# A change to a kernel

A Trainium2 kernel in raw Bass. Each change is traced through the code before it is run; then its result is given, and at the end why.

## The inputs

From the reference program:

~~~python
D_MODEL = 1024
BATCH = 1
SEQ = 256
DEPTH = 2
N_MIXERS = 2
N_LRU = (DEPTH + 1) // 2
N_FOX = DEPTH // 2
D_RNN = D_MODEL
LRU_BLOCKS = 16
LRU_BLOCK_DIM = D_RNN // LRU_BLOCKS
CONV_WIDTH = 4
LRU_C = 8.0
N_HEADS = 16
HEAD_DIM = D_MODEL // N_HEADS
Q_BLOCK = 128
D_FF = 4 * D_MODEL
EPS = 1e-6
NEG_INF = -1e30
DEPTH_2 = 1
SB_WIDTH = D_MODEL // 2
SB_HEAD_DIM = 64
SB_HEADS = SB_WIDTH // SB_HEAD_DIM
SB_BLOCK = 128
HGRN_WIDTH = D_MODEL // 2
HGRN_HEAD_DIM = 128
HGRN_HEADS = HGRN_WIDTH // HGRN_HEAD_DIM
HGRN_CHUNK = 64
N_EXPERTS = 32
TOP_K = 4
D_FF_2 = D_MODEL
SWIGLU_ALPHA = 1.702
SWIGLU_LIMIT = 7.0
EXPERT_BLOCK = 128
DEEPNORM_ALPHA = (2 * DEPTH_2) ** 0.25
DEEPNORM_BETA = (8 * DEPTH_2) ** -0.25
LN_EPS = 1e-5
RMS_EPS = 1e-6
IN_SPLITS = (SB_WIDTH, SB_WIDTH, SB_WIDTH, HGRN_WIDTH, HGRN_WIDTH, HGRN_WIDTH, HGRN_WIDTH, D_MODEL, D_MODEL)
IN_WIDTH = sum(IN_SPLITS)
_drawn_inputs = setup_inputs
def setup_inputs(seed=0):
    out = dict(first_inputs(seed))
    for name, value in second_inputs(seed + 1).items():
        if name != "x":
            out[name + "_2"] = value
    return out
def setup_inputs(seed=0):
    import zlib
    import numpy as np
    out = dict(_drawn_inputs(seed))
    spreads = {}
    factors = {'mix_norm': 3.349,
     'lru_b_r': 3.881,
     'lru_b_i': 2.952,
     'fox_q_gain': 8.0,
     'fox_k_gain': 7.45,
     'hgrn_lb_logits_2': 28.173,
     'hgrn_norm_g_2': 29.556,
     'router_b_2': 16.643,
     'expert_b_up_2': 26.175,
     'expert_b_down_2': 8.0,
     'ln2_b_2': 2.738}
    for name, (base, spread) in spreads.items():
        noise = np.random.default_rng([zlib.crc32(name.encode()), seed]).standard_normal(out[name].shape)
        drawn = base * np.exp(spread * noise) if base else spread * noise
        out[name] = __import__('jax').numpy.asarray(drawn.astype(out[name].dtype))
    for name, factor in factors.items():
        out[name] = (out[name] * factor).astype(out[name].dtype)
    return out
~~~

## The kernel

This version passes the check below. Parts that the changes do not touch are left out, as marked.

~~~python
from contextlib import ExitStack
import concourse.bass as bass
import concourse.mybir as mybir
F32 = mybir.dt.float32
F32R = mybir.dt.float32r
I32 = mybir.dt.int32
U32 = mybir.dt.uint32
ALU = mybir.AluOpType
ACT = mybir.ActivationFunctionType
AX = mybir.AxisListType
P = 128
T = 256
TT = T // P
D = 1024
KD = D // P
NH, HD = 16, 64
SBH, SBW = 8, 512
HGH, HGD, HGW = 4, 128, 512
# ... lines 19 to 25 stand in the diff
LN_EPS = 1e-5
NEG = -1e30
KEEP12 = -4096
ALPHA = 2.0 ** 0.25
SWIGLU_ALPHA, SWIGLU_LIMIT = 1.702, 7.0
LEVELS = 7
GRIFFIN, MLP, FOX, HYBRID, PANELS = 0, (6, 30), 22, 46, 61
class Steps:
    def __init__(self, sem):
        self.sem, self.n = sem, 0
    def step(self):
        self.n += 1
        return self.sem, 1
    def last(self):
        return self.sem, self.n
# ... lines 41 to 47 stand in the diff
        self.const_built, self.cols_T, self.cols_ready = sem("const_built"), sem("cols_transposed"), sem("cols_ready")
        self.squared, self.variance, self.rooted = sem("squared"), sem("variance_ready"), sem("rooted")
        self.normed, self.normed_T, self.hT_ready = sem("normed"), sem("normed_transposed"), sem("hT_ready")
        self.out_first, self.x_updated = sem("out_first_tile_done"), sem("x_updated")
# ... lines 52 to 82 left out
        self.moe_zeroed, self.moe_const = sem("moe_zeroed"), sem("moe_const")
        self.ln_var, self.ln_root, self.ln_done = sem("ln_variance"), sem("ln_rooted"), sem("ln_done")
        self.logits, self.top, self.top_exp = sem("logits_done"), sem("top_negated"), sem("top_exp")
        self.chosen, self.placed, self.counted = sem("chosen"), sem("placed"), sem("counted")
# ... lines 87 to 91 left out
        self.up_done, self.u_taken = sem("up_done"), sem("up_read")
        self.glu_made, self.sig_done, self.activated = sem("glu_made"), sem("sig_done"), sem("activated")
        self.act_T, self.act_copied = sem("act_T"), sem("act_copied")
        self.down_done, self.y_copied = sem("down_done"), sem("y_copied")
        self.gated_T, self.scatter_copied = sem("gated_T"), sem("scatter_copied")
        self.scattered, self.summed = sem("scattered"), sem("summed")
        self.lin_made = sem("lin_made")
        self.extra_pe, self.extra_dve, self.extra_act = sem("extra_pe"), sem("extra_dve"), sem("extra_act")
def flat(t):
    return t.rearrange("p a b -> p (a b)")
class Kernel:
    def __init__(self, nc, ctx, a, out):
        self.nc, self.ctx, self.a, self.out = nc, ctx, a, out
        self.s = Events(nc, ctx)
# ... lines 106 to 112 stand in the diff
        self.hT = self.sb("hT", [P, KD, T])
        self.rms_stats = self.sb("rms_stats", [P, 4, TT])
        self.rows = self.sb("param_rows", [P, P])
        self.ident = self.sb("ident", [P, P])
        self.ones = self.sb("ones", [P, P])
# ... lines 118 to 128 stand in the diff
            "q_gain": 104, "k_gain": 105}
    def col(self, name, n, skip=0):
        at = self.COLS[name] + skip
        return self.cols[:, at:at + n]
SMALL_LOADS = 12
def setup_pool(k):
    G, s, pool = k.nc.gpsimd, k.s, k.pool
    G.memset(k.rows[:], 0.0).then_inc(s.const_built, 1)
# ... lines 137 to 139 left out
    G.affine_select(out=k.ident[:], in_=k.ident[:], compare_op=ALU.not_equal, fill=1.0, base=0,
                    pattern=[[-1, P]], channel_multiplier=1).then_inc(s.const_built, 1)
    G.affine_select(out=k.before[:], in_=k.ones[:], compare_op=ALU.is_gt, fill=0.0, base=0,
                    pattern=[[1, P]], channel_multiplier=-1).then_inc(s.const_built, 1)
    G.affine_select(out=k.after_[:], in_=k.ones[:], compare_op=ALU.is_gt, fill=0.0, base=0,
                    pattern=[[-1, P]], channel_multiplier=1).then_inc(s.const_built, 1)
def setup_act(k):
    A, s, a, rows = k.nc.scalar, k.s, k.a, k.rows
    for tt in range(TT):
        A.dma_start(k.x[:, tt, :], a["x"][0, tt * P:(tt + 1) * P, :]).then_inc(s.x_loaded, 16)
    A.wait_ge(s.const_built, 1)
    A.dma_start(rows[0:16, :], a["mix_norm"].rearrange("l (c p) -> (l c) p", p=P)).then_inc(s.small, 16)
    A.dma_start(rows[16:32, :], a["mlp_norm"].rearrange("l (c p) -> (l c) p", p=P)).then_inc(s.small, 16)
    A.dma_start(rows[32:64, :], a["lru_conv_w"][0].rearrange("l (c p) -> (l c) p", p=P)).then_inc(s.small, 16)
    A.dma_start(rows[64:72, :], a["lru_conv_b"][0].rearrange("(c p) -> c p", p=P)).then_inc(s.small, 16)
    A.dma_start(rows[72:80, :], a["lru_b_r"][0].rearrange("(c n) p -> c (n p)", n=2)).then_inc(s.small, 16)
    A.dma_start(rows[80:88, :], a["lru_b_i"][0].rearrange("(c n) p -> c (n p)", n=2)).then_inc(s.small, 16)
    A.dma_start(rows[88:96, :], a["lru_lambda"][0].rearrange("(c p) -> c p", p=P)).then_inc(s.small, 16)
    A.dma_start(rows[96:104, :], a["hgrn_lb_logits_2"].rearrange("l (c p) -> (l c) p", p=P)).then_inc(s.small, 16)
    for i, name in enumerate(("fox_q_gain", "fox_k_gain")):
        for half in range(2):
            A.dma_start(rows[104 + i:105 + i, half * HD:(half + 1) * HD], a[name]).then_inc(s.small, 16)
def setup_pe(k):
    M, s = k.nc.tensor, k.s
    M.wait_ge(s.const_built, 4)
    M.wait_ge(s.small, 16 * SMALL_LOADS)
    M.transpose(k.psB[0][:, 0, 0:P], k.rows[:], k.ident[:]).then_inc(s.cols_T, 1)
def setup_dve(k):
    V, s = k.nc.vector, k.s
# ... lines 169 to 171 left out
def weights_sp(k):
    S, s, a = k.nc.sync, k.s, k.a
    cols = lambda w, j: (w[:, j * 512:(j + 1) * 512].rearrange("(k p) n -> p k n", p=P), KD)
    rows = lambda w, j: (w[j * 512:(j + 1) * 512, :].rearrange("(k p) n -> p k n", p=P), 4)
# ... lines 176 to 181 left out
    sources += mlp(0) + [cols(fox_in, j) for j in range(6)] + [rows(fox_out, j) for j in range(2)] + mlp(1)
    sources += [cols(hy_in, j) for j in range(11)]
    sources += [rows(a["w_branch_sb_2"][0], 0), rows(a["w_branch_hgrn_2"][0], 0), rows(hy_out, 0), rows(hy_out, 1)]
    S.wait_ge(s.x_loaded, 16 * TT)
    S.wait_ge(s.small, 16 * SMALL_LOADS)
    for p, (source, parts) in enumerate(sources):
        if p >= RING:
            S.wait_ge(s.consumed, p - RING + 1)
        S.dma_start(k.panel(p, parts), source).then_inc(s.panel_in[p % RING], 16)
def arrived(k, p):
    return k.s.panel_in[p % RING], 16 * (p // RING + 1)
GROUPS = ((range(2),), (range(1), range(1, 2)), (range(2),), (range(1), range(1, 2)))
GROUP_OF = (0, 1, 3, 4)
# ... lines 195 to 201 stand in the diff
        for tt in tiles:
            A.wait_ge(*x_ready(k, r, tt))
            A.activation(xn[:, tt, :], k.x[:, tt, :], ACT.Square, accum_out=st[:, 0, tt:tt + 1]).then_inc(s.squared, 1)
        at = slice(tiles[0], tiles[-1] + 1)
        A.wait_ge(s.variance, GROUP_OF[r] + g + 1)
        A.activation(st[:, 2, at], st[:, 1, at], ACT.Sqrt).then_inc(s.rooted, 1)
def newton_rsqrt(V, dve, ms, y, t):
# ... lines 209 to 212 left out
    V.tensor_scalar(t, t, -0.5, 1.5, ALU.mult, ALU.add).then_inc(*dve.step())
# ... lines 214 to 216 left out
def rms_dve(k, r, gain):
    V, s, dve, st, xn = k.nc.vector, k.s, k.dve, k.rms_stats, xn_of(k)
    for g, tiles in enumerate(GROUPS[r]):
        at = slice(tiles[0], tiles[-1] + 1)
        ms, y, t = st[:, 1, at], st[:, 2, at], st[:, 3, at]
        V.wait_ge(s.squared, 2 * r + tiles[-1] + 1)
        V.tensor_scalar(ms, st[:, 0, at], 1.0 / D, EPS, ALU.mult, ALU.add).then_inc(s.variance, 1)
# ... lines 224 to 227 left out
        for tt in tiles:
            V.wait_ge(*x_ready(k, r, tt))
            V.tensor_scalar(xn[:, tt, :], k.x[:, tt, :], st[:, 2, tt:tt + 1], None, ALU.mult).then_inc(s.normed, 1)
        for tt in tiles:
# ... lines 232 to 236 left out
def rms_pe(k, r):
    M, s, xn = k.nc.tensor, k.s, xn_of(k)
    for tt in range(TT):
        ps = flat(k.psB[tt][:]).rearrange("p (k t) -> p k t", t=P)
        M.wait_ge(s.normed, 2 * r + tt + 1)
# ... lines 242 to 247 left out
def project_T(k, p, ps):
    M, w, out = k.nc.tensor, k.panel(p, KD), by_four(ps)
# ... lines 250 to 253 left out
    last.then_inc(k.s.consumed, 1)
def project_nat(k, p, ps):
    M, w = k.nc.tensor, k.panel(p, KD)
    M.wait_ge(*arrived(k, p))
    for tt in range(TT):
        for c in range(KD):
            last = M.matmul(ps[:, tt, :], k.hT[:, c, tt * P:(tt + 1) * P], w[:, c, :], start=(c == 0), stop=(c == KD - 1))
    last.then_inc(k.s.consumed, 1)
def accumulate_nat(k, p, aT, first, last):
    M, s, w = k.nc.tensor, k.s, k.panel(p, 4)
# ... lines 264 to 267 left out
    for c, tt in steps:
        for half in range(2):
# ... lines 270 to 273 left out
    mm.then_inc(s.consumed, 1)
def add_to_x_dve(k, first, p, n):
    V, s = k.nc.vector, k.s
    for tt in range(TT):
        if tt == 0:
            V.wait_ge(s.out_first, first)
        else:
            V.wait_ge(s.consumed, p + 1)
        V.tensor_tensor(k.x[:, tt, :], k.x[:, tt, :], flat(k.psA[:, 2 * tt:2 * tt + 2, :]), ALU.add).then_inc(s.x_updated, 1)
class GriffinTiles:
    def __init__(self, k, c):
        sb = lambda n, shape: k.sb(n, shape, ctx=c)
# ... lines 286 to 296 left out
    G, s = k.nc.gpsimd, k.s
# ... lines 298 to 300 left out
    M, s = k.nc.tensor, k.s
# ... lines 302 to 324 left out
    A, s, a, act = k.nc.scalar, k.s, k.a, k.act
# ... lines 326 to 328 left out
        for half in range(2):
# ... lines 330 to 335 left out
    A.activation(u, u, ACT.Exp, scale=-1.0).then_inc(s.lam_exp, 1)
    for j in range(2):
        h4 = slice(4 * j, 4 * j + 4)
        for n, (ps, to, bias) in enumerate(((g.r_ps, g.ra, "b_r"), (g.i_ps, g.ib, "b_i"))):
# ... lines 340 to 353 left out
    V, s, dve = k.nc.vector, k.s, k.dve
# ... lines 355 to 366 left out
    for odd in (13, 11, 9, 7, 5, 3, 1):
# ... lines 368 to 438 left out
def mlp_dve(k, layer, t):
    V, s = k.nc.vector, k.s
    hT = k.hT[:].rearrange("p k t -> p (k t)")
# ... lines 442 to 446 left out
        to = lambda v: v.rearrange("p (a b) -> p a b", b=view.shape[2])
# ... lines 448 to 455 left out
    def activation(j):
        n = 8 * layer + j
        V.wait_ge(s.a_high, n + 1)
        if j >= 2:
            V.wait_ge(s.part_done, 32 * layer + 8 * (j // 2))
        V.tensor_tensor(t.a[j % 2][1][:], t.sq[j % 2][:], t.a[j % 2][0][:].bitcast(F32), ALU.subtract).then_inc(s.a_low, 1)
# ... lines 462 to 473 left out
    for tt in range(TT):
        V.tensor_copy(k.x[:, tt, :], flat(k.psA[:, 2 * tt:2 * tt + 2, :])).then_inc(s.x_updated, 1)
def mlp_act(k, layer, t):
    A, s = k.nc.scalar, k.s
    hT = k.hT[:].rearrange("p k t -> p (k t)")
# ... lines 479 to 490 left out
        to = t.w[i % 2][0][:].rearrange("p (a b) -> p a b", b=view.shape[2])
        A.activation(to, view, ACT.Copy).then_inc(s.w_high, 1)
    def activation(j):
        n = 8 * layer + j
        A.wait_ge(s.part_done, 32 * layer + 8 * (j // 2) + 2 * (j % 2) + 2)
        if j:
            A.wait_ge(s.u_squared, n)
        A.activation(t.relu[:], flat(k.psB[j % 2][:]), ACT.Relu).then_inc(s.u_read, 1)
        A.wait_ge(s.u_read, n + 1)
        if j >= 2:
            A.wait_ge(s.a_low, n - 1)
        A.activation(t.sq[j % 2][:], t.relu[:], ACT.Square).then_inc(s.u_squared, 1)
        A.wait_ge(s.u_squared, n + 1)
        if j >= 2:
            A.wait_ge(s.part_done, 32 * layer + 8 * (j // 2))
        A.activation(t.a[j % 2][0][:], t.sq[j % 2][:], ACT.Copy).then_inc(s.a_high, 1)
# ... lines 507 to 518 left out
def mlp_pe(k, layer, t):
    M, s = k.nc.tensor, k.s
    M.wait_ge(s.x_updated, 4 * layer + 2)
    for tt in range(TT):
        for half in range(2):
# ... lines 524 to 527 left out
    for i in range(32):
# ... lines 529 to 544 left out
        else:
# ... lines 546 to 548 left out
            at = [v[:].rearrange("p (k t) -> p k t", t=T) for v in t.a[j - 2]]
# ... lines 550 to 560 left out
        sb = lambda n, shape: k.sb(n, shape, ctx=c)
# ... lines 562 to 578 left out
    G, s, pool = k.nc.gpsimd, k.s, k.pool
# ... lines 580 to 585 left out
    G.affine_select(out=f.c_sel[:], in_=f.c_sel[:], compare_op=ALU.not_equal, fill=-1.0, base=0,
                    pattern=[[-1, NH], [0, P]], channel_multiplier=1).then_inc(s.fox_masks, 1)
    for at in (0, 2 * P):
        G.affine_select(out=f.mask[:, at:at + P], in_=f.mask[:, at:at + P], compare_op=ALU.is_ge, fill=NEG, base=0,
                        pattern=[[-1, P]], channel_multiplier=1).then_inc(s.fox_masks, 1)
# ... lines 591 to 593 left out
        for tt in range(TT):
# ... lines 595 to 597 left out
    M = k.nc.tensor
# ... lines 599 to 603 left out
        last = M.matmul(out[:, g, 1, :], pT[:, g, 2 * P:3 * P], vh[:, 1, :], start=False, stop=True)
    return last
def fox_pe(k, f):
    M, s = k.nc.tensor, k.s
# ... lines 608 to 614 left out
        last = M.matmul(k.psA[0:NH, 0, 0:T], f.wf[:, c, :], k.hT[:, c, :], start=(c == 0), stop=(c == KD - 1))
# ... lines 616 to 630 left out
    for g in range(PAIRS + 2):
        if g < PAIRS:
            S = k.psA[:, 2 * (g % 2):2 * (g % 2) + 2, :]
# ... lines 634 to 662 left out
    A, s, a, act = k.nc.scalar, k.s, k.a, k.act
# ... lines 664 to 698 left out
def fox_dve(k, f):
    V, s, dve = k.nc.vector, k.s, k.dve
# ... lines 701 to 729 left out
    for g in range(4):
        out, c0 = by_four(k.psB[g % 2]), 4 * (g % 2)
# ... lines 732 to 734 left out
        else:
            for half in range(2):
                rows = slice(64 * half, 64 * half + 64)
# ... lines 738 to 741 left out
    for g in range(PAIRS + 2):
# ... lines 743 to 752 left out
        if g < PAIRS:
            S, sc, hs = k.psA[:, 2 * (g % 2):2 * (g % 2) + 2, :], f.score[g % 2], slice(2 * g, 2 * g + 2)
# ... lines 755 to 767 left out
        sb = lambda n, shape: k.sb(n, shape, ctx=c)
# ... lines 769 to 790 left out
        sb = lambda n, shape: k.sb(n, shape, ctx=c)
# ... lines 792 to 794 left out
        self.S = sb("hg_scores", [P, HGH * TT, P])
# ... lines 796 to 800 left out
    G, s, pool = k.nc.gpsimd, k.s, k.pool
# ... lines 802 to 808 left out
    G.affine_select(out=h.mask[:, 0:T], in_=h.mask[:, 0:T], compare_op=ALU.is_gt, fill=0.0, base=0,
                    pattern=[[1, T]], channel_multiplier=-1).then_inc(*pool.step())
    G.affine_select(out=h.mask[:, T:], in_=h.mask[:, T:], compare_op=ALU.is_gt, fill=0.0, base=0,
                    pattern=[[1, P]], channel_multiplier=-1).then_inc(*pool.step())
# ... lines 813 to 825 left out
    G, s = k.nc.gpsimd, k.s
# ... lines 827 to 834 left out
    M, s = k.nc.tensor, k.s
# ... lines 836 to 877 left out
        j, tt = n // 2, n % 2
# ... lines 879 to 897 left out
        last = M.matmul(out[:, n, :], kv[:, n, :], qv[:, n, :], start=True, stop=True)
# ... lines 899 to 913 left out
        last = M.matmul(k.psB[1][:, 0, hd * P:(hd + 1) * P], v.K[1][:, hd, 0:P], v.Q[1][:, hd, P:], start=True, stop=True)
# ... lines 915 to 922 left out
        last = M.matmul(k.psB[1][:, 1, cols], v.S[:, 2 * hd + 1, :], h.hv[:, 1, cols], start=False, stop=True)
# ... lines 924 to 940 left out
    A, s, act = k.nc.scalar, k.s, k.act
# ... lines 942 to 1013 left out
def hybrid_dve(k, h, t, v):
    V, s, dve, lb = k.nc.vector, k.s, k.dve, h.lb
# ... lines 1016 to 1051 left out
        to = h.o_sb[:, :, 256 * g:256 * g + 256].rearrange("p t (h d) -> p h t d", d=HD)
# ... lines 1053 to 1055 left out
    for half in range(2):
        rows = slice(64 * half, 64 * half + 64)
# ... lines 1058 to 1107 left out
    for l in range(LEVELS):
# ... lines 1109 to 1114 left out
        V.copy_predicated(v.S[:], mk, level_out(k.psB[l % 2])).then_inc(s.level_read, 1)
# ... lines 1116 to 1123 left out
    V.tensor_reduce(v.st[:, 0], sq.rearrange("p t (h d) -> p (t h) d", d=HGD), axis=AX.X, op=ALU.add).then_inc(*dve.step())
    V.wait_ge(*dve.last())
    V.tensor_scalar(v.st[:, 0], v.st[:, 0], 1.0 / HGD, EPS, ALU.mult, ALU.add).then_inc(s.hg_var, 1)
# ... lines 1127 to 1133 left out
    V.wait_ge(s.late, 112)
# ... lines 1135 to 1140 left out
    V.wait_ge(s.consumed, HYBRID + 12)
# ... lines 1142 to 1144 left out
    V.wait_ge(s.consumed, HYBRID + 13)
# ... lines 1146 to 1148 left out
    V.tensor_tensor(g2[0], g2[0], g2[1], ALU.add).then_inc(s.merged, 1)
    for g in range(2):
        V.wait_ge(s.nat_T, 11 + g)
        V.tensor_copy(k.hT[:, 4 * g:4 * g + 4, :], by_four(k.psB[g])).then_inc(s.nat_evicted, 1)
    for tt in range(TT):
        if tt == 0:
            V.wait_ge(s.out_first, 5)
        else:
            V.wait_ge(s.consumed, PANELS)
        V.scalar_tensor_tensor(k.x[:, tt, :], k.x[:, tt, :], ALPHA, flat(k.psA[:, 2 * tt:2 * tt + 2, :]),
                               ALU.mult, ALU.add).then_inc(s.x_updated, 1)
# ... lines 1160 to 1166 stand in the diff
        self.gate = sb("gate_of_token", [P, TT, NE + 1])
        self.brow = sb("b_up", [P, 2 * D])
        self.brow_of = sb("b_up_selector", [P, SLOTS])
        self.iota = sb("iota", [P, T])
        self.one_hot = sb("one_hot", [P, TT, SLOTS])
        self.weighted = sb("gated_one_hot", [P, TT, P])
# ... lines 1173 to 1181 stand in the diff
        self.rw = sb("router_w", [P, KD, NE])
        self.rb = sb("router_b", [P, NE])
        self.bdown = sb("b_down", [P, D])
        self.gT = sb("gate_T", [P, T])
        self.logit = sb("logits", [P, TT, NE])
# ... lines 1187 to 1192 left out
        self.sel = sb("chosen", [P, TT, NE])
        self.choice = sb("choices", [P, TT, TOPK, NE])
        self.gated_choice = sb("gated_choices", [P, TT, TOPK, NE])
        self.xg_x = sb("extra_gathered_T", [P, 4, 2, SLOTS])
        self.scatter_x = sb("extra_scatter_matrix", [P, T])
        self.y_x = sb("extra_out", [P, 512])
        self.bn = [sb("bn_stats", [P, TT, 2, 6]) for _ in range(2)]
        self.mv = [sb("mean_var", [P, TT, 2]) for _ in range(2)]
        self.ln_work = [sb("ln_work", [P, 3, TT]) for _ in range(2)]
# ... lines 1202 to 1213 stand in the diff
    G.iota(m.iota[:], pattern=[[1, T]], base=0, channel_multiplier=0, allow_small_or_imprecise_dtypes=True)
    G.memset(m.slot[:], -1.0)
# ... lines 1216 to 1229 stand in the diff
    V.wait_ge(*dve.last())
    for tt in range(TT):
        V.bn_aggr(mv[:, tt, :], bn[:, tt]).then_inc(*dve.step())
    V.wait_ge(*dve.last())
    V.tensor_scalar(w[:, 0], mv[:, :, 1], LN_EPS, None, ALU.add).then_inc(s.ln_var, 1)
# ... lines 1235 to 1241 stand in the diff
    V.wait_ge(s.ln_var, n + 1)
    V.reciprocal(w[:, 1], w[:, 1]).then_inc(*dve.step())
    V.wait_ge(*dve.last())
    newton_rsqrt(V, dve, w[:, 0], w[:, 1], w[:, 2])
    for tt in range(TT):
        V.scalar_tensor_tensor(x[:, tt, :], x[:, tt, :], w[:, 1, tt:tt + 1], bias, ALU.mult, ALU.add).then_inc(s.ln_done, 1)
EXTRA = {"pe": 9, "dve": 12, "act": 6}
EXTRAS = T // SLOTS - 1
def wait_for_expert(E, s, e):
    for event, at, share in ((s.up_done, 2, 1), (s.gathered, 2, 1), (s.scattered, 3, 2), (s.act_T, 2, 1),
                             (s.down_done, 2, 1), (s.gated_T, 2, 1), (s.gather_copied, 2, 1), (s.act_copied, 2, 1),
                             (s.y_copied, 2, 1), (s.scatter_copied, 2, 1), (s.built, 4, 2), (s.gated, 3, 2),
                             (s.rows_copied, 2, 1), (s.rows_T, 2, 1), (s.u_taken, 2, 1), (s.activated, 2, 1),
                             (s.selected, 2, 1), (s.summed, 3, 2)):
        E.wait_ge(event, at + e * share)
def extra_step(s, engine, e, i, n):
    steps = EXTRA[engine]
    sem = {"pe": s.extra_pe, "dve": s.extra_dve, "act": s.extra_act}[engine]
    return sem, (n - steps) + i * steps + e * (EXTRAS * steps)
def extra_passes(E, s, e, tokens, engine, one_pass):
    own = extra_step(s, engine, e, 1, 1)[0]
    with E.If(tokens > SLOTS):
        wait_for_expert(E, s, e)
        E.sem_inc(s.settled, 1)
        with E.Fori(1, EXTRAS + 1) as i:
            with E.If(tokens > i * SLOTS):
                one_pass(i)
                for other in EXTRA:
                    E.wait_ge(*extra_step(s, other, e, i, EXTRA[other]))
                E.sem_inc(s.settled, 1)
            with E.Else():
                E.sem_inc(own, EXTRA[engine])
    with E.Else():
        E.sem_inc(own, EXTRAS * EXTRA[engine])
def moe_pe(k, m):
    nc, M, s = k.nc, k.nc.tensor, k.s
    def gather():
        for tt in range(TT):
# ... lines 1280 to 1282 left out
    def transpose_rows():
        for n in range(4):
            at = 256 * (n // 2) + n % 2
            last = M.transpose(m.XT[:, n * P:(n + 1) * P], m.xrows[:, at:at + 255:2], k.ident[:])
        return last
    def transpose_activated(frees):
        for n in range(4):
            last = M.transpose(m.AT[:, n * P:(n + 1) * P], m.glu[:, n::4], k.ident[:])
            if n == 0 and frees:
                last.then_inc(s.consumed, 1)
        return last
    def transpose_weighted(frees):
        for tt in range(TT):
            last = M.transpose(m.AT[:, tt * P:(tt + 1) * P], m.weighted[:, tt, :], k.ident[:])
            if tt == 0 and frees:
                last.then_inc(s.consumed, 1)
        return last
    def halves(ps, lhsT, rhs, **flags):
        M.matmul(ps[0:SLOTS], lhsT, rhs[0], **flags)
        return M.matmul(ps[SLOTS:P], lhsT, rhs[1], **flags)
    def up_bias():
# ... lines 1304 to 1326 stand in the diff
        transpose_pe(k, k.x, 4 * g, 4, k.psB[g], k.ident[:])
    W = k.psA
    M.wait_ge(s.nat_evicted, 12)
    M.wait_ge(s.late, LATE_MOE)
    for tt in range(TT):
        for c in range(KD):
            last = M.matmul(W[:, tt, 0:NE], k.hT[:, c, tt * P:(tt + 1) * P], m.rw[:, c, :], start=(c == 0), stop=(c == KD - 1))
    last.then_inc(s.logits, 1)
    M.wait_ge(s.chosen, 1)
    M.matmul(W[:, 2, 0:NE], k.before[:], m.sel[:, 0], start=True, stop=True)
    M.matmul(W[:, 3, 0:NE], k.ones[:], m.sel[:, 0], start=True, stop=False)
    M.matmul(W[:, 3, 0:NE], k.before[:], m.sel[:, 1], start=False, stop=True)
    M.matmul(W[:, 0, 0:NE], k.ones[:], m.sel[:, 0], start=True, stop=False)
    M.matmul(W[:, 0, 0:NE], k.ones[:], m.sel[:, 1], start=False, stop=True).then_inc(s.placed, 1)
    for event in (s.up_done, s.act_T, s.down_done, s.gated_T, s.scattered):
        M.sem_inc(event, 1)
# ... lines 1343 to 1345 left out
    transpose_rows().then_inc(s.rows_T, 1)
    M.wait_ge(s.gate_ready, 1)
    for tt in range(TT):
# ... lines 1349 to 1355 stand in the diff
                            start=True, stop=True)
        last.then_inc(s.bias_products, 1)
# ... lines 1358 to 1380 stand in the diff
            M.wait_ge(s.y_copied, 1 + e)
            M.wait_ge(s.scatter_copied, 1 + e)
# ... lines 1383 to 1415 stand in the diff
            transpose_rows().then_inc(s.extra_pe, 1)
# ... lines 1417 to 1434 stand in the diff
            M.wait_ge(*act_step(6))
            scatter_tile(0, m.scatter_x, m.y_x).then_inc(s.extra_pe, 1)
# ... lines 1437 to 1444 stand in the diff
        M.wait_ge(s.summed, 1 + 2 * NE + tt)
        scatter_tile(tt, m.scatter, m.y).then_inc(s.scattered, 1)
def moe_act(k, m):
# ... lines 1448 to 1462 stand in the diff
                            accum_out=m.st[:, tt, 1:2])
    last.then_inc(s.top_exp, 1)
    for event in (s.act_copied, s.y_copied, s.scatter_copied):
        A.sem_inc(event, 1)
    A.wait_ge(s.gathered, 1)
    A.activation(m.xrows[:], m.XR, ACT.Copy).then_inc(s.rows_copied, 1)
    A.wait_ge(s.rows_T, 1)
    A.activation(m.xg[:], m.xT, ACT.Copy).then_inc(s.gather_copied, 1)
    A.wait_ge(s.moe_const, 1)
    A.wait_ge(s.counted, 1)
    A.sem_inc(s.settled, 1)
# ... lines 1474 to 1480 stand in the diff
        A.wait_ge(s.down_done, 1 + e)
        A.activation(m.actT[:], m.at4, ACT.Copy).then_inc(s.act_copied, 1)
        A.wait_ge(s.rows_T, 2 + e)
        A.wait_ge(s.up_done, 2 + e)
# ... lines 1485 to 1491 stand in the diff
            pe_step = lambda n: extra_step(s, "pe", e, i, n)
            A.wait_ge(*pe_step(1))
            A.activation(m.xrows[:], m.XR, ACT.Copy).then_inc(s.extra_act, 1)
# ... lines 1495 to 1501 stand in the diff
            A.activation(m.y_x[:], m.DN, ACT.Copy).then_inc(s.extra_act, 1)
            A.wait_ge(*pe_step(7))
            A.activation(m.scatter_x[:], m.at2, ACT.Copy).then_inc(s.extra_act, 1)
        extra_passes(A, s, e, tokens, "act", one_pass)
    layer_norm_act(k, m, 1)
def moe_dve(k, m):
    nc, V, s, dve = k.nc, k.nc.vector, k.s, k.dve
    W = k.psA
    V.wait_ge(s.x_updated, 10)
    layer_norm_dve(k, m, 0, k.x)
    for g in range(2):
        V.wait_ge(s.nat_T, 13 + g)
        V.tensor_copy(k.hT[:, 4 * g:4 * g + 4, :], by_four(k.psB[g])).then_inc(s.nat_evicted, 1)
    V.wait_ge(s.logits, 1)
    V.tensor_tensor(m.logit[:], W[:, 0:TT, 0:NE], m.rb[:].unsqueeze(1).to_broadcast([P, TT, NE]),
                    ALU.add).then_inc(*dve.step())
    V.wait_ge(*dve.last())
    for tt in range(TT):
        V.max(m.top[:, tt, :], m.logit[:, tt, :]).then_inc(*dve.step())
    V.wait_ge(*dve.last())
    for tt in range(TT):
# ... lines 1523 to 1527 left out
    V.wait_ge(s.moe_const, 1)
    numbers = m.iota[:, 0:NE].unsqueeze(1).to_broadcast([P, TOPK, NE])
    for tt in range(TT):
# ... lines 1531 to 1533 left out
    V.tensor_reduce(m.sel[:], m.choice[:].rearrange("p t j e -> p t e j"), axis=AX.X, op=ALU.add).then_inc(s.chosen, 1)
    V.wait_ge(s.placed, 1)
    V.scalar_tensor_tensor(m.slot[:, :, 0:NE], W[:, 2:4, 0:NE], 1.0, m.sel[:], ALU.add, ALU.mult).then_inc(*dve.step())
    V.wait_ge(*dve.last())
    V.tensor_scalar(m.slot[:, :, 0:NE], m.slot[:, :, 0:NE], -1.0, None, ALU.add).then_inc(*dve.step())
    slots_ready = dve.last()
    V.tensor_copy(m.cnt[:], W[0:1, 0, 0:NE]).then_inc(s.counted, 1)
    for event in (s.activated, s.gated):
        V.sem_inc(event, 1)
    V.wait_ge(*slots_ready)
    def choose(e, ids, out, gated):
        for tt in range(TT):
# ... lines 1546 to 1555 left out
    even, odd = (flat(m.U)[:, i::2] for i in range(2))
# ... lines 1557 to 1564 left out
    for tt in range(TT):
# ... lines 1566 to 1568 left out
    V.tensor_reduce(m.gate[:, :, 0:NE], m.gated_choice[:].rearrange("p t j e -> p t e j"), axis=AX.X,
                    op=ALU.add).then_inc(s.gate_ready, 1)
    V.wait_ge(s.gate_T, 1)
    V.tensor_copy(m.gT[0:NE, :], m.S[0:NE, 0, 0:T]).then_inc(s.gT_copied, 1)
    V.wait_ge(s.bias_products, 1)
    V.scalar_tensor_tensor(m.acc[:, 0, :], k.x[:, 0, :], ALPHA, flat(m.S[:]), ALU.mult, ALU.add).then_inc(s.u_taken, 1)
    V.wait_ge(s.bias_products, 2)
    V.scalar_tensor_tensor(m.acc[:, 1, :], k.x[:, 1, :], ALPHA, flat(k.psA[:, 2:4, :]), ALU.mult,
                           ALU.add).then_inc(s.summed, 1)
    V.wait_ge(s.gate_ready, 1)
    V.wait_ge(s.counted, 1)
    V.sem_inc(s.settled, 1)
    with V.Fori(0, NE) as e:
        tokens = nc.values_load(m.cnt[0:1, bass.ds(e, 1)], min_val=0, max_val=T, engines=[V.engine])
# ... lines 1583 to 1585 left out
        V.wait_ge(s.u_taken, 1 + e)
        V.wait_ge(s.activated, 1 + e)
        V.wait_ge(s.summed, 1 + e * 2)
        V.wait_ge(s.gathered, 1 + e)
        for one in choose(e + 1, m.iota[:, 0:SLOTS], m.one_hot, False):
            one.then_inc(s.built, 1)
        V.wait_ge(s.gated_T, 1 + e)
        for one in choose(e, m.iota[:, 0:SLOTS], m.weighted, True):
# ... lines 1594 to 1606 stand in the diff
            add_tile(tt).then_inc(s.summed, 1)
        def one_pass(i):
            own = lambda n: extra_step(s, "dve", e, i, n)
            pe_step = lambda n: extra_step(s, "pe", e, i, n)
            ids = m.iota[:, bass.ds(i * SLOTS, SLOTS)]
            for one in choose(e, ids, m.one_hot, False):
                one.then_inc(s.extra_dve, 1)
# ... lines 1614 to 1626 stand in the diff
            for one in choose(e, ids, m.weighted, True):
                one.then_inc(s.extra_dve, 1)
            V.wait_ge(*pe_step(8))
            add_tile(0).then_inc(s.extra_dve, 1)
            V.wait_ge(*pe_step(9))
            add_tile(1).then_inc(s.extra_dve, 1)
        extra_passes(V, s, e, tokens, "dve", one_pass)
    for tt in range(TT):
        V.wait_ge(s.scattered, 2 + 2 * NE + tt)
        V.wait_ge(s.summed, 1 + 2 * NE)
        add_tile(tt).then_inc(s.summed, 1)
    V.wait_ge(s.summed, 3 + 2 * NE)
    layer_norm_dve(k, m, 1, m.acc)
# ... lines 1640 to 1655 stand in the diff
    S.wait_ge(s.stored, 16 * TT)
def build(nc, ctx, arrays, out):
    k = Kernel(nc, ctx, arrays, out)
# ... lines 1659 to 1664 left out
    rms_dve(k, 0, k.col("mix", KD))
    rms_pe(k, 0)
    with ExitStack() as c:
# ... lines 1668 to 1692 left out
    with ExitStack() as c:
        h = HybridTiles(k, c)
        with ExitStack() as c3:
            t = StickTiles(k, c3)
        v = LevelTiles(k, c, h)
        hybrid_pool(k, h)
        levels_pool(k, h, v)
# ... lines 1700 to 1705 stand in the diff
    moe_pe(k, m)
    moe_dve(k, m)
# ... lines 1708 to 1730 left out
~~~

## The check

Each version is built for the chip and then run in the instruction-level simulator with its race detector on. The run must end, and the outputs must be finite and agree with the reference within bounds. A version can fail by a data race, a semaphore race, a deadlock, NaN or inf, wrong values, a read of memory that it has not written, or a refusal by the build. The simulator fills memory that was never written with NaN and refuses most reads of bytes that still belong to an earlier tile. The race detector takes semaphore waits and drains, with what follows from them, as order. Queue order serves between TensorE's matmuls and transposes, except in the row-tile case below; on another engine it does not order a compute instruction's write after an earlier compute instruction's read, whatever the distance. It also counts as data races, when nothing orders them, two engines on one PSUM bank and 32-partition quadrant, reads included; two matmuls from different row tiles of one tiling mode into one bank and quadrant; and two Pool instructions in which different Q7 cores both read or both write the same 16 partitions, the cores being counted from each operand's start partition. A wait on an engine's compute instruction covers its earlier compute instructions. Most reads of SBUF or PSUM bytes last written under another tensor's name are refused, padding included.

## Change 1, to the kernel above

~~~diff
--- before.py
+++ after.py
@@ -19,7 +19,7 @@
 NE, TOPK = 32, 4
 SLOTS = 64
 RING = 4
-XRING = 6
+XRING = 8
 PANEL = 4096
 HALF = PANEL // 2
 EPS = 1e-6
@@ -41,7 +41,9 @@
 class Events:
     def __init__(self, nc, ctx):
         sem = lambda name: ctx.enter_context(nc.semaphore(name))
-        self.panel_in = [sem(f"panel_in_slot{i}") for i in range(XRING)]
+        self.panel_in = [sem(f"panel_in_slot{i}") for i in range(RING)]
+        self.expert_in = [sem(f"expert_slot{i}_in") for i in range(XRING)]
+        self.released, self.ln2_loaded = sem("panels_released"), sem("ln2_loaded")
         self.consumed = sem("panels_consumed")
         self.x_loaded, self.small, self.late = sem("x_loaded"), sem("small_loaded"), sem("late_loaded")
         self.stored, self.settled = sem("stored"), sem("settled")
@@ -106,7 +108,6 @@
         sem = lambda name: Steps(ctx.enter_context(nc.semaphore(name)))
         self.dve, self.act, self.pool = sem("dve_step"), sem("act_step"), sem("pool_step")
         self.made = 0
-        self.ring = self.sb("panel_ring", [P, XRING, PANEL])
         self.psA = self.ps("psA", [P, 4, 512])
         self.psB = [self.ps(f"psB{j}", [P, 2, 512]) for j in range(2)]
         self.x = self.sb("x", [P, TT, D])
@@ -118,11 +119,17 @@
         self.before = self.sb("before", [P, P])
         self.after_ = self.sb("after_", [P, P])
         self.cols = self.sb("param_cols", [P, P])
+        self.xn = self.sb("normed", [P, TT, D])
+        self.ring_ctx = ExitStack()
+        self.ring = self.sb("panel_ring", [P, RING, PANEL], ctx=self.ring_ctx)
     def sb(self, name, shape, dt=F32, ctx=None):
         self.made = self.made + 1
         return (ctx or self.ctx).enter_context(self.nc.sbuf_tensor(f"{name}_{self.made}", shape, dt))
     def ps(self, name, shape, dt=F32):
         return self.ctx.enter_context(self.nc.psum_tensor(name, shape, dt))
+    def expert_ring(self):
+        self.ring_ctx.close()
+        self.ring = self.sb("expert_ring", [P, XRING, PANEL])
     def panel(self, p, parts):
         return self.ring[:, p % RING, :].rearrange("p (k n) -> p k n", k=parts)
     COLS = {"mix": 0, "mlp": 16, "conv_w": 32, "conv_b": 64, "b_r": 72, "b_i": 80, "lam": 88, "lb": 96,
@@ -195,7 +202,7 @@
 def x_ready(k, r, tt):
     return (k.s.x_loaded, 16 * TT) if r == 0 else (k.s.x_updated, 2 * (r - 1) + tt + 1)
 def xn_of(k):
-    return k.ring[:, RING, 0:TT * D].rearrange("p (t n) -> p t n", t=TT)
+    return k.xn
 def rms_act(k, r):
     A, s, st, xn = k.nc.scalar, k.s, k.rms_stats, xn_of(k)
     for g, tiles in enumerate(GROUPS[r]):
@@ -1160,7 +1167,8 @@
 class MoeTiles:
     def __init__(self, k):
         sb = k.sb
-        self.ln = sb("ln_params", [P, 4, D])
+        self.ln1 = sb("ln_params", [P, 2, D])
+        self.ln = [self.ln1, flat(k.hT[:]).rearrange("p (i n) -> p i n", i=2)]
         self.acc = sb("moe_sum", [P, TT, D])
         self.cnt = sb("expert_counts", [1, NE], I32)
         self.slot = sb("slot_of_token", [P, TT, NE + 1])
@@ -1173,9 +1181,8 @@
         self.scatter = sb("scatter_matrix", [P, T])
         self.xrows = sb("gathered_rows", [P, 512])
         self.xg = sb("gathered_T", [P, 4, 2, SLOTS])
-        self.glu, self.lin, self.sig = sb("glu", [P, 512]), sb("linear", [P, 512]), sb("swish_gate", [P, 512])
+        self.glu, self.lin, self.sig, self.y = (flat(k.xn[:])[:, 512 * i:512 * i + 512] for i in range(4))
         self.actT = sb("activated_T", [P, 4, P])
-        self.y = sb("expert_out", [P, 512])
         self.U, self.AT, self.DN = k.psA[:, 0:2, :], k.psA[:, 2, :], k.psA[:, 3, :]
         self.S = k.psB[0]
         self.XR, self.XT = k.psB[1][:, 0, :], k.psB[1][:, 1, :]
@@ -1202,12 +1209,12 @@
         self.at4 = self.AT.rearrange("p (n s) -> p n s", s=P)
         self.at2 = self.AT[:, 0:T]
         self.xT = self.XT.rearrange("p (b h s) -> p b h s", b=4, h=2)
-        self.order = [4, 5] + [(PANELS + r) % RING for r in range(RING)]
-        self.panel = [k.ring[:, slot, :].rearrange("p (k n) -> p k n", k=2 if j < 4 else 4)
-                      for j, slot in enumerate(self.order)]
-LATE_MOE, SMALL_MOE = 112 + 64, 16 * (SMALL_LOADS + 4)
+EXPERT_SLOTS = ((1, 2, 3, 4, 5, 6), (7, 0, 3, 4, 5, 6))
+def expert_panel(k, odd, j):
+    return k.ring[:, EXPERT_SLOTS[odd][j], :].rearrange("p (k n) -> p k n", k=2 if j < 4 else 4)
+LATE_MOE, BIASES = 112 + 64, 16 * (SMALL_LOADS + 2)
 def moe_pool(k, m):
-    G, s = k.nc.gpsimd, k.s
+    nc, G, s = k.nc, k.nc.gpsimd, k.s
     G.wait_ge(s.x_updated, 10)
     G.memset(m.bdown[:], 0.0).then_inc(s.moe_zeroed, 1)
     G.memset(m.brow[:], 0.0).then_inc(s.moe_zeroed, 1)
@@ -1216,14 +1223,28 @@
     G.memset(m.gate[:], 0.0)
     G.memset(m.gT[:], 0.0)
     G.memset(m.scatter[:], 0.0)
-    G.memset(m.y[:], 0.0).then_inc(s.moe_const, 1)
+    G.memset(m.y, 0.0).then_inc(s.moe_const, 1)
+    G.wait_ge(s.counted, 1)
+    G.sem_inc(s.settled, 1)
+    with G.Fori(0, NE) as e:
+        tokens = nc.values_load(m.cnt[0:1, bass.ds(e, 1)], min_val=0, max_val=T, engines=[G.engine])
+        with G.If(tokens > SLOTS):
+            with G.If(tokens < 2 * SLOTS + 1):
+                for step in (3, 4, 6):
+                    G.wait_ge(*extra_step(s, "pe", e, 1, step))
+                    G.sem_inc(s.released, 2)
+            with G.Else():
+                G.wait_ge(*extra_step(s, "pe", e, EXTRAS, EXTRA["pe"]))
+                G.sem_inc(s.released, 6)
+        with G.Else():
+            G.sem_inc(s.released, 6)
 def layer_norm_act(k, m, n):
     A, s, w = k.nc.scalar, k.s, m.ln_work[n]
     A.wait_ge(s.ln_var, n + 1)
     A.activation(w[:, 1], w[:, 0], ACT.Sqrt).then_inc(s.ln_root, 1)
 def layer_norm_dve(k, m, n, x):
     V, s, dve = k.nc.vector, k.s, k.dve
-    bn, mv, w, gain, bias = m.bn[n], m.mv[n], m.ln_work[n], m.ln[:, 2 * n, :], m.ln[:, 2 * n + 1, :]
+    bn, mv, w, gain, bias = m.bn[n], m.mv[n], m.ln_work[n], m.ln[n][:, 0, :], m.ln[n][:, 1, :]
     for tt in range(TT):
         for h in range(2):
             V.bn_stats(bn[:, tt, h, :], x[:, tt, h * 512:(h + 1) * 512]).then_inc(*dve.step())
@@ -1235,7 +1256,7 @@
     if n == 0:
         V.wait_ge(s.late, LATE_MOE)
     else:
-        V.wait_ge(s.small, SMALL_MOE)
+        V.wait_ge(s.ln2_loaded, 32)
     for tt in range(TT):
         V.scalar_tensor_tensor(x[:, tt, :], x[:, tt, :], mv[:, tt, 0:1], gain, ALU.subtract, ALU.mult).then_inc(*dve.step())
     V.wait_ge(s.ln_root, n + 1)
@@ -1304,23 +1325,25 @@
         for q in range(2):
             halves(m.U[:, q, :], m.brow_of[:], [m.brow[:, c:c + 512] for c in (512 * q, D + 512 * q)],
                    start=True, stop=False)
-    def up_panel(inp, j):
+    def up_panel(inp, odd, j):
+        panel = expert_panel(k, odd, j)
         for r in range(2):
             for q in range(2):
                 last = halves(m.U[:, q, :], inp[:, (2 * j + r) % 4, (2 * j + r) // 4, :],
-                              [m.panel[j][:, r, c:c + 512] for c in (512 * q, D + 512 * q)],
+                              [panel[:, r, c:c + 512] for c in (512 * q, D + 512 * q)],
                               start=False, stop=(j == 3 and r == 1))
         return last
-    def down_panel(j):
+    def down_panel(odd, j):
+        panel = expert_panel(k, odd, 4 + j)
         for r in range(4):
             c = 4 * j + r
             last = halves(m.DN, m.actT[:, r, j * SLOTS:(j + 1) * SLOTS],
-                          [m.panel[4 + j][:, r, c0:c0 + 512] for c0 in (0, 512)], start=(c == 0), stop=(c == KD - 1))
+                          [panel[:, r, c0:c0 + 512] for c0 in (0, 512)], start=(c == 0), stop=(c == KD - 1))
         return last
     def scatter_tile(tt, matrix, rows):
         for half in range(2):
             r = slice(half * SLOTS, (half + 1) * SLOTS)
-            last = M.matmul(m.S[:, half, :], matrix[r, tt * P:(tt + 1) * P], rows[r, :], start=True, stop=True)
+            last = M.matmul(m.S[:, half, :], matrix[r, tt * P:(tt + 1) * P], rows[r], start=True, stop=True)
         return last
     M.wait_ge(s.ln_done, 2)
     for g in range(2):
@@ -1349,7 +1372,7 @@
         last = M.transpose(m.S[0:NE, 0, tt * P:(tt + 1) * P], m.gate[:, tt, 0:NE], k.ident[:])
     last.then_inc(s.gate_T, 1)
     M.wait_ge(s.gT_copied, 1)
-    M.wait_ge(s.small, SMALL_MOE)
+    M.wait_ge(s.small, BIASES)
     for tt, ps in enumerate((m.S, k.psA[:, 2:4, :])):
         for half in range(2):
             last = M.matmul(ps[:, half, :], m.gT[:, tt * P:(tt + 1) * P], m.bdown[:, half * 512:(half + 1) * 512],
@@ -1358,23 +1381,20 @@
     M.wait_ge(s.moe_const, 1)
     M.wait_ge(s.counted, 1)
     M.sem_inc(s.settled, 1)
-    with M.Fori(0, NE) as e:
+    def expert(e, odd, pair):
         def panel_in(j):
-            slot = m.order[j]
-            before = 0 if slot >= RING else (PANELS - 1 - slot) // RING + 1
-            M.wait_ge(s.panel_in[slot], 16 * (before + 1) + e * 16)
-        def dense(free):
+            rounds = pair * 2 + odd if j >= 2 else pair
+            M.wait_ge(s.expert_in[EXPERT_SLOTS[odd][j]], rounds * 16 + 16)
+        def dense():
             M.wait_ge(s.gather_copied, 1 + e)
             M.wait_ge(s.u_taken, 1 + e)
             M.wait_ge(s.selected, 1 + e)
             up_bias()
             for j in range(3):
                 panel_in(j)
-                last = up_panel(m.xg, j)
-                if free:
-                    last.then_inc(s.consumed, 1)
+                up_panel(m.xg, odd, j).then_inc(s.consumed, 1)
             panel_in(3)
-            up_panel(m.xg, 3).then_inc(s.up_done, 1)
+            up_panel(m.xg, odd, 3).then_inc(s.up_done, 1)
             M.wait_ge(s.built, 4 + e * 2)
             M.wait_ge(s.rows_copied, 1 + e)
             gather().then_inc(s.gathered, 1)
@@ -1383,33 +1403,23 @@
             M.wait_ge(s.summed, 1 + e * 2)
             scatter_tile(0, m.scatter, m.y).then_inc(s.scattered, 1)
             M.wait_ge(s.activated, 2 + e)
-            transpose_activated(free).then_inc(s.act_T, 1)
+            transpose_activated(True).then_inc(s.act_T, 1)
             M.wait_ge(s.rows_copied, 2 + e)
             transpose_rows().then_inc(s.rows_T, 1)
             M.wait_ge(s.act_copied, 2 + e)
             panel_in(4)
-            last = down_panel(0)
-            if free:
-                last.then_inc(s.consumed, 1)
+            down_panel(odd, 0).then_inc(s.consumed, 1)
             M.wait_ge(s.summed, 2 + e * 2)
             scatter_tile(1, m.scatter, m.y).then_inc(s.scattered, 1)
             panel_in(5)
-            down_panel(1).then_inc(s.down_done, 1)
+            down_panel(odd, 1).then_inc(s.down_done, 1)
             M.wait_ge(s.gated, 3 + e * 2)
-            transpose_weighted(free).then_inc(s.gated_T, 1)
+            transpose_weighted(True).then_inc(s.gated_T, 1)
         tokens = nc.values_load(m.cnt[0:1, bass.ds(e, 1)], min_val=0, max_val=T, engines=[M.engine])
-        with M.If(tokens < SLOTS + 1):
-            dense(True)
-        with M.Else():
-            dense(False)
+        dense()
         def one_pass(i):
             dve_step = lambda n: extra_step(s, "dve", e, i, n)
             act_step = lambda n: extra_step(s, "act", e, i, n)
-            def free_two(step):
-                M.wait_ge(*extra_step(s, "pe", e, i, step))
-                M.sem_inc(s.settled, 1)
-                with M.If(tokens < 2 * SLOTS + 1):
-                    M.sem_inc(s.consumed, 2)
             M.wait_ge(*dve_step(2))
             gather().then_inc(s.extra_pe, 1)
             M.wait_ge(*act_step(1))
@@ -1417,18 +1427,15 @@
             M.wait_ge(*dve_step(3))
             M.wait_ge(*act_step(2))
             up_bias()
-            up_panel(m.xg_x, 0)
-            up_panel(m.xg_x, 1).then_inc(s.extra_pe, 1)
-            free_two(3)
-            up_panel(m.xg_x, 2)
-            up_panel(m.xg_x, 3).then_inc(s.extra_pe, 1)
-            free_two(4)
+            up_panel(m.xg_x, odd, 0)
+            up_panel(m.xg_x, odd, 1).then_inc(s.extra_pe, 1)
+            up_panel(m.xg_x, odd, 2)
+            up_panel(m.xg_x, odd, 3).then_inc(s.extra_pe, 1)
             M.wait_ge(*dve_step(7))
             transpose_activated(False).then_inc(s.extra_pe, 1)
             M.wait_ge(*act_step(4))
-            down_panel(0)
-            down_panel(1).then_inc(s.extra_pe, 1)
-            free_two(6)
+            down_panel(odd, 0)
+            down_panel(odd, 1).then_inc(s.extra_pe, 1)
             M.wait_ge(*dve_step(10))
             M.wait_ge(*act_step(5))
             transpose_weighted(False).then_inc(s.extra_pe, 1)
@@ -1437,8 +1444,9 @@
             M.wait_ge(*dve_step(11))
             scatter_tile(1, m.scatter_x, m.y_x).then_inc(s.extra_pe, 1)
         extra_passes(M, s, e, tokens, "pe", one_pass)
-        with M.If(tokens > 2 * SLOTS):
-            M.sem_inc(s.consumed, 6)
+    with M.Fori(0, NE // 2) as pair:
+        for odd in range(2):
+            expert(pair * 2 + odd, odd, pair)
     M.wait_ge(s.y_copied, 1 + NE)
     M.wait_ge(s.scatter_copied, 1 + NE)
     for tt in range(TT):
@@ -1448,15 +1456,16 @@
     nc, A, s, a = k.nc, k.nc.scalar, k.s, k.a
     A.wait_ge(s.x_updated, 10)
     for i, name in enumerate(("ln1_g_2", "ln1_b_2")):
-        A.dma_start(m.ln[:, i, :], a[name][0].partition_broadcast(P)).then_inc(s.late, 16)
+        A.dma_start(m.ln1[:, i, :], a[name][0].partition_broadcast(P)).then_inc(s.late, 16)
     A.dma_start(m.rw[:], a["router_w_2"][0].rearrange("(k p) n -> p k n", p=P)).then_inc(s.late, 16)
     A.dma_start(m.rb[:], a["router_b_2"][0].partition_broadcast(P)).then_inc(s.late, 16)
     A.wait_ge(s.moe_zeroed, 2)
     A.dma_start(m.brow[0:NE, :], a["expert_b_up_2"][0]).then_inc(s.small, 16)
     A.dma_start(m.bdown[0:NE, :], a["expert_b_down_2"][0]).then_inc(s.small, 16)
+    layer_norm_act(k, m, 0)
+    A.wait_ge(s.logits, 1)
     for i, name in enumerate(("ln2_g_2", "ln2_b_2")):
-        A.dma_start(m.ln[:, 2 + i, :], a[name][0].partition_broadcast(P)).then_inc(s.small, 16)
-    layer_norm_act(k, m, 0)
+        A.dma_start(m.ln[1][:, i, :], a[name][0].partition_broadcast(P)).then_inc(s.ln2_loaded, 16)
     A.wait_ge(s.top, 1)
     for tt in range(TT):
         last = A.activation(m.gts[:, tt, :], m.top[:, tt, 0:TOPK], ACT.Exp, bias=m.st[:, tt, 0:1],
@@ -1474,7 +1483,7 @@
     with A.Fori(0, NE) as e:
         tokens = nc.values_load(m.cnt[0:1, bass.ds(e, 1)], min_val=0, max_val=T, engines=[A.engine])
         A.wait_ge(s.glu_made, 1 + e)
-        A.activation(m.sig[:], m.glu[:], ACT.Sigmoid, scale=SWIGLU_ALPHA).then_inc(s.sig_done, 1)
+        A.activation(m.sig, m.glu, ACT.Sigmoid, scale=SWIGLU_ALPHA).then_inc(s.sig_done, 1)
         A.wait_ge(s.gathered, 2 + e)
         A.activation(m.xrows[:], m.XR, ACT.Copy).then_inc(s.rows_copied, 1)
         A.wait_ge(s.act_T, 2 + e)
@@ -1485,7 +1494,7 @@
         A.activation(m.xg[:], m.xT, ACT.Copy).then_inc(s.gather_copied, 1)
         A.wait_ge(s.down_done, 2 + e)
         A.wait_ge(s.scattered, 3 + e * 2)
-        A.activation(m.y[:], m.DN, ACT.Copy).then_inc(s.y_copied, 1)
+        A.activation(m.y, m.DN, ACT.Copy).then_inc(s.y_copied, 1)
         A.wait_ge(s.gated_T, 2 + e)
         A.activation(m.scatter[:], m.at2, ACT.Copy).then_inc(s.scatter_copied, 1)
         def one_pass(i):
@@ -1495,7 +1504,7 @@
             A.wait_ge(*pe_step(2))
             A.activation(m.xg_x[:], m.xT, ACT.Copy).then_inc(s.extra_act, 1)
             A.wait_ge(*extra_step(s, "dve", e, i, 4))
-            A.activation(m.sig[:], m.glu[:], ACT.Sigmoid, scale=SWIGLU_ALPHA).then_inc(s.extra_act, 1)
+            A.activation(m.sig, m.glu, ACT.Sigmoid, scale=SWIGLU_ALPHA).then_inc(s.extra_act, 1)
             A.wait_ge(*pe_step(5))
             A.activation(m.actT[:], m.at4, ACT.Copy).then_inc(s.extra_act, 1)
             A.wait_ge(*pe_step(6))
@@ -1594,13 +1603,13 @@
             one.then_inc(s.gated, 1)
         V.wait_ge(s.act_T, 1 + e)
         V.wait_ge(s.up_done, 2 + e)
-        V.tensor_scalar(m.glu[:], even, SWIGLU_LIMIT, None, ALU.min).then_inc(s.glu_made, 1)
-        V.tensor_scalar(m.lin[:], odd, -SWIGLU_LIMIT, SWIGLU_LIMIT, ALU.max, ALU.min).then_inc(s.u_taken, 1)
+        V.tensor_scalar(m.glu, even, SWIGLU_LIMIT, None, ALU.min).then_inc(s.glu_made, 1)
+        V.tensor_scalar(m.lin, odd, -SWIGLU_LIMIT, SWIGLU_LIMIT, ALU.max, ALU.min).then_inc(s.u_taken, 1)
         V.wait_ge(s.u_taken, 2 + e)
-        V.scalar_tensor_tensor(m.lin[:], m.lin[:], 1.0, m.glu[:], ALU.add, ALU.mult).then_inc(s.lin_made, 1)
+        V.scalar_tensor_tensor(m.lin, m.lin, 1.0, m.glu, ALU.add, ALU.mult).then_inc(s.lin_made, 1)
         V.wait_ge(s.lin_made, 1 + e)
         V.wait_ge(s.sig_done, 1 + e)
-        V.tensor_tensor(m.glu[:], m.lin[:], m.sig[:], ALU.mult).then_inc(s.activated, 1)
+        V.tensor_tensor(m.glu, m.lin, m.sig, ALU.mult).then_inc(s.activated, 1)
         select_bias(e + 1).then_inc(s.selected, 1)
         for tt in range(TT):
             V.wait_ge(s.scattered, 2 + tt + e * 2)
@@ -1614,13 +1623,13 @@
             V.wait_ge(*pe_step(1))
             select_bias(e).then_inc(s.extra_dve, 1)
             V.wait_ge(*pe_step(4))
-            V.tensor_scalar(m.glu[:], even, SWIGLU_LIMIT, None, ALU.min).then_inc(s.extra_dve, 1)
-            V.tensor_scalar(m.lin[:], odd, -SWIGLU_LIMIT, SWIGLU_LIMIT, ALU.max, ALU.min).then_inc(s.extra_dve, 1)
+            V.tensor_scalar(m.glu, even, SWIGLU_LIMIT, None, ALU.min).then_inc(s.extra_dve, 1)
+            V.tensor_scalar(m.lin, odd, -SWIGLU_LIMIT, SWIGLU_LIMIT, ALU.max, ALU.min).then_inc(s.extra_dve, 1)
             V.wait_ge(*own(5))
-            V.scalar_tensor_tensor(m.lin[:], m.lin[:], 1.0, m.glu[:], ALU.add, ALU.mult).then_inc(s.extra_dve, 1)
+            V.scalar_tensor_tensor(m.lin, m.lin, 1.0, m.glu, ALU.add, ALU.mult).then_inc(s.extra_dve, 1)
             V.wait_ge(*own(6))
             V.wait_ge(*extra_step(s, "act", e, i, 3))
-            V.tensor_tensor(m.glu[:], m.lin[:], m.sig[:], ALU.mult).then_inc(s.extra_dve, 1)
+            V.tensor_tensor(m.glu, m.lin, m.sig, ALU.mult).then_inc(s.extra_dve, 1)
             V.wait_ge(*pe_step(6))
             V.wait_ge(*own(7))
             select_bias(e + 1).then_inc(s.extra_dve, 1)
@@ -1640,16 +1649,38 @@
 def moe_sp(k, m):
     S, s = k.nc.sync, k.s
     w_up, w_down = k.a["expert_w_up_2"][0], k.a["expert_w_down_2"][0]
+    def load(e, odd, j):
+        at = slice(e, e + 1) if isinstance(e, int) else bass.ds(e, 1)
+        if j < 4:
+            source = w_up[at, j * 256:(j + 1) * 256, :]
+        else:
+            source = w_down[at, (j - 4) * 512:(j - 3) * 512, :]
+        S.dma_start(expert_panel(k, odd, j), source.rearrange("o (p k) n -> p (o k) n", p=P)).then_inc(
+            s.expert_in[EXPERT_SLOTS[odd][j]], 16)
+    def slot_free(e, j):
+        n = e * 6 + (j - 5 if j >= 2 else j - 11)
+        S.wait_ge(s.released, n)
+        S.sem_inc(s.settled, 1)
+        S.wait_ge(s.consumed, n + PANELS)
     S.wait_ge(s.late, LATE_MOE)
-    with S.Fori(0, NE) as e:
-        for j, slot in enumerate(m.order):
-            if j < 4:
-                source = w_up[bass.ds(e, 1), j * 256:(j + 1) * 256, :]
-            else:
-                source = w_down[bass.ds(e, 1), (j - 4) * 512:(j - 3) * 512, :]
-            S.wait_ge(s.consumed, PANELS - 5 + j + e * 6)
-            S.sem_inc(s.settled, 1)
-            S.dma_start(m.panel[j], source.rearrange("o (p k) n -> p (o k) n", p=P)).then_inc(s.panel_in[slot], 16)
+    for j in range(6):
+        if j < 3:
+            S.wait_ge(s.consumed, PANELS - 3 + j)
+        else:
+            S.wait_ge(s.x_updated, 10)
+        load(0, 0, j)
+    for j in range(6):
+        if j == 1:
+            S.wait_ge(s.consumed, PANELS)
+        elif j >= 2:
+            slot_free(1, j)
+        load(1, 1, j)
+    with S.Fori(1, NE // 2) as pair:
+        for odd in range(2):
+            for j in range(6):
+                slot_free(pair * 2 + odd, j)
+                S.sem_inc(s.settled, 1)
+                load(pair * 2 + odd, odd, j)
     for tt in range(TT):
         S.wait_ge(s.ln_done, 2 + tt + 1)
         S.dma_start(k.out[0, tt * P:(tt + 1) * P, :], m.acc[:, tt, :]).then_inc(s.stored, 16)
@@ -1700,6 +1731,7 @@
         hybrid_act(k, h, t, v)
         hybrid_pe(k, h, t, v)
         hybrid_dve(k, h, t, v)
+    k.expert_ring()
     m = MoeTiles(k)
     moe_pool(k, m)
     moe_act(k, m)
~~~

### Trace

1. Hunks in order.
- `XRING` goes from 6 to 8. `panel_in` shrinks to `RING` = 4 semaphores. `expert_in` (8), `released` and `ln2_loaded` are new.
- `k.xn` [P,2,1024] gets its own tensor. `panel_ring` has 4 slots in `ring_ctx`. `expert_ring()` closes it and allocates 8 slots.
- `xn_of` returns `k.xn`.
- MoeTiles: LN1 parameters stay in `ln1`, and LN2 parameters are viewed over `k.hT`. `glu, lin, sig, y` are views of `k.xn`.
- `EXPERT_SLOTS` holds two slot orders. `BIASES` replaces `SMALL_MOE`.
- Pool gains a loop that raises `released`.
- PE: the loop becomes 16 pairs, `consumed` always rises by 6 per expert, and `free_two` is gone.
- ACT: the LN2 loads move after `logits`. DVE: operands become views. SP: a two-expert prologue, then a loop over pairs.
- `k.expert_ring()` is called before `MoeTiles`.

2. Space in the MoE phase, in bytes per partition. Persistent: x, hT and xn are 3*8192 = 24576, six [P,128] tiles are 3072, rms_stats 32: 27680. Expert ring: 8*16384 = 131072, so 158752.
MoE tiles: ln1, acc, brow 24576; cnt 128; slot and gate 528; brow_of 256; iota 1024; one_hot 512; weighted 1024; scatter 1024; xrows, xg, actT 6144; rw 1024; rb 128; bdown 4096; gT 1024; logit and sel 512; choice and gated_choice 2048; xg_x 2048; scatter_x 1024; y_x 2048; LN work 272. That sums to 49440.
The total is 208192 against about 212,800, leaving about 4,600. Lines 1187 to 1192 are left out. They hold things like `top`, `st` and `gts`; the printed indexing of those shows tens of bytes each. The sum looks tight but fitting. Earlier phases shrink: 64+8 KiB replaces 96 KiB.

3. Does the expert ring land on bytes still in use? `panel_ring` is the last persistent allocation printed, so slots 0 to 3 should coincide with the old slots. The final panels are 57, 58, 59, 60 in slots 1, 2, 3, 0. Expert 0 loads j=0,1,2 into slots 1,2,3 after `consumed` 58, 59, 60, which are exactly the releases of panels 57, 58, 59. Expert 1, j=1, goes into slot 0 after 61. Slots 4 to 7 overlay hybrid tiles, and their loads wait for `x_updated` 10.
In addition, SP first waits for `late` 176, whose last 64 come from ACT DMAs issued after `x_updated` 10. The DVE instruction giving `x_updated` 10 waited for `consumed` PANELS, which covers PE's earlier work. ACT's and Pool's last hybrid accesses are in omitted lines; their results feed PE and DVE in the printed flow.

4. Names and first reads. All expert slots are written by DMA under `expert_ring` before PE's `panel_in(j)` passes. `weights_sp` uses `k.panel` at emission; its call is left out. `glu` and `lin` are written by DVE before use, `sig` by ACT, and `y` by `G.memset(m.y, 0.0)` before `moe_const`. PE waits for `moe_const` and then reads y in the first scatter. The four views cover 4*512 = 2048 elements of xn, exactly its size. The last old reader of xn is `rms_pe(k, 3)`, far before `x_updated` 10.

5. Is `rows[r]` legal? `m.y` is [128,512] and `m.y_x` is a handle of the same shape. Indexing with one slice gives [64,512], the same operand as before, with the same row tile as `matrix[r, ...]`.

6. LN2 in hT. `m.ln[1]` is [P,2,1024] over 2048 elements. Who reads hT last? The router matmuls, and their last one increments `logits`. ACT waits for `logits` 1 before the DMA. The DVE evictions into hT precede those matmuls through `nat_evicted` 12. The only later readers printed are in `layer_norm_dve(k, m, 1, m.acc)` after `ln2_loaded` 32, both DMAs in full. Could moving `layer_norm_act(k, m, 0)` earlier deadlock? It needs `ln_var` 1, and DVE's `late` 176 needs DMAs already issued. `top` comes after `logits`. That order is sound.
`small` now totals 16*14 = 224 = `BIASES`, covering brow and bdown.

7. PE waits for panels. Slots 3 to 6 are loaded once per expert: expert 0 needs 16, expert 1 needs 32, expert 31 needs 512, matching `rounds = pair*2+odd`. Slots 1, 2, 7, 0 are loaded once per pair: pair 0 gives 16, pair 7 gives 128, pair 15 gives 256. These agree. No second load of a slot is in flight before PE has waited for the first, since SP needs its release.

8. `consumed` per expert: up panels 0,1,2 give 1,2,3; the first activated transpose, after panel 3, gives 4; down panel 0 gives 5; the first weighted transpose, after down panel 1, gives 6. PE is one source in order. SP for expert e, j>=2 wants 6e+j-5 = 6(e-1)+j+1, the release of panel j of e-1. For j<2 it wants 6e+j-11 = 6(e-2)+j+1, two experts back, matching the slot tables. Values: e=1, j=2 gives 3; e=2, j=0 gives 1; e=16, j=3 gives 94; e=31, j=5 gives 186, below 192.

9. Can extra passes lose a panel early? Extra steps are gather 1, rows 2, up 0/1 3, up 2/3 4, activated 5, down 6, weighted 7, scatters 8 and 9. For 65 to 128 tokens Pool waits for 3+27e, 4+27e, 6+27e and releases 2 each: panels 0-1, 2-3, 4-5. For more tokens it waits for 27+27e, which is reached even if pass 3 is skipped by `sem_inc(own, 9)`. With 64 or fewer it releases 6 at once, and the dense use is still held by `consumed`. Pool can run ahead only across experts without extras. SP demands both counts, so the load is ordered after both readers.

10. Semaphore order. `released` comes from Pool alone. For `extra_pe`, PE waits for its own ninth step before any `sem_inc(own, ...)`, so matmul and sequencer increments do not overlap. Pool's waits use the same kind of threshold as DVE's. `m.cnt` is read by Pool after `counted` 1 and never rewritten.

11. Deadlock round trip at expert 1: dense(1) needs slot 3, which needs `consumed` 64 and `released` 3. Both come from expert 0's dense and extras, which need only expert 0's panels, loaded unconditionally. At e=2, j=0, SP has already issued all of expert 1. The ring closes no cycle. The removed `M.sem_inc(s.consumed, 6)` is replaced by the unconditional dense increments.

12. DMA shapes: slice(0,1) and ds(e,1) both yield [1,256,2048] to [128,2,2048] and [1,512,1024] to [128,4,1024], matching `expert_panel`. Eight more semaphores and a doubled PE body (registers for two `tokens`) are mild build risks that the printed lines cannot settle.

13. Weighing: no fault found. The riskiest access is the SP load into slots 3 to 6 while an extra pass may still read them; `S.wait_ge(s.released, n)` together with `S.wait_ge(s.consumed, n + PANELS)` closes it. What remains is space, and hybrid accesses in omitted lines. The forecast is a pass.

Verdict before the run: it passes the check (chance of passing: 83 in 100).

### Result

The version passed the check. It also gave the right result on a Trainium2 chip.

## Why change 1 passed

A near version failed with a semaphore race:

~~~text
SemaphoreRace: PE (I-5799) waits for semaphore $115 small_loaded >= 224, which can be met by Activation (I-5574) (incremented it to 208), Activation (I-5575) (incremented it to 224) and also by Activation (I-5579) (incremented it to 240), Activation (I-5580) (incremented it to 256): on hardware the wait may pass after either.
~~~

From that version to this one (the hunks that bear on the fault; 3 others are left out):

~~~diff
--- before.py
+++ after.py
@@ -1213,5 +1213,5 @@
 def expert_panel(k, odd, j):
     return k.ring[:, EXPERT_SLOTS[odd][j], :].rearrange("p (k n) -> p k n", k=2 if j < 4 else 4)
-LATE_MOE, BIASES, SMALL_MOE = 112 + 64, 16 * (SMALL_LOADS + 2), 16 * (SMALL_LOADS + 4)
+LATE_MOE, BIASES = 112 + 64, 16 * (SMALL_LOADS + 2)
 def moe_pool(k, m):
     nc, G, s = k.nc, k.nc.gpsimd, k.s
~~~

The easiest thing to break was the moved load of the second layer norm's parameters. They now overlay `k.hT`, so their DMAs wait for `s.logits`. PE still needs only the two bias loads, and waits with `M.wait_ge(s.small, BIASES)`, which is 16 * 14 = 224.

In the near version the LN2 DMAs also incremented `small`, up to 256. The message names I-5574 and I-5575 (to 208 and 224) and I-5579 and I-5580 (to 240 and 256) as increments that can meet the wait for 224. The DMA page gives the hardware reason: each DMA's engines finish independently, so with two DMAs in flight on one semaphore, early increments of a later one can fill the count. PE could then read `m.bdown` before it had landed. The message states the race itself.

Here `.then_inc(s.ln2_loaded, 16)` and `V.wait_ge(s.ln2_loaded, 32)` take those increments away. `small` ends at 192 + 32 = 224, so the wait needs every increment in full. The kernel before the change was protected differently: PE waited for `SMALL_MOE` = 256, the total of all 16 loads.

The trace in hindsight. The forecast was right. Step 6 decided it: "`small` now totals 16*14 = 224 = `BIASES`", and `ln2_loaded` 32 takes both LN2 loads in full. It did not spell out that a wait below the total races when an increment it does not count is ordered neither after the wait nor after the increments it counts. Recounted: the space sum of the printed tiles gives 208192 bytes with about 4,600 left; the slot waits give 3, 1, 94 and 186; the semaphore growth is 8. Steps 2 and 3 rested partly on left-out lines (the tiles between `logits` and `chosen`, the last hybrid accesses), and step 4 on the left-out call of `weights_sp`. The pass settles the space and register doubts of steps 2 and 12 and, for the simulator's check, the hybrid overlap; the chip run gave the right result.

To carry over. When a change splits or delays DMAs that share a semaphore, check that each increment a wait does not count is ordered after the wait or after the increments it counts. If a reader waits for only some of the loads, the others need such an order or their own semaphore.
